# A change to a kernel

A Trainium2 kernel in Tile. Each change is traced through the code before it is run; then its result is given, and at the end why.

## The reference

~~~python
import jax, jax.numpy as jnp
from jax import lax
import numpy as np
D_MODEL = 1024
BATCH = 1
SEQ = 1024
DEPTH = 1
CHUNK = 64
N_PREV_CHUNKS = 8
BAND_CHUNKS = N_PREV_CHUNKS + 1
N_HEADS = 16
HEAD_DIM = 64
D_ATTN = N_HEADS * HEAD_DIM
D_CONV = D_MODEL
CONV_WIDTH = 3
MAX_REL = 256
D_FF = 4 * D_MODEL
N_BRANCHES = 2
EPS = 1e-6
NEG_INF = -1e30
kernel_name = "chunk_causal_hybrid_attn_shortconv_block"
def rms_norm(x, g):
    xf = x.astype(jnp.float32)
    y = xf * lax.rsqrt(jnp.mean(xf * xf, axis=-1, keepdims=True) + EPS)
    return (y * g.astype(jnp.float32)).astype(x.dtype)
def chunk_band(t):
    b, nc, c, h, dh = t.shape
    tp = jnp.pad(t, ((0, 0), (N_PREV_CHUNKS, 0), (0, 0), (0, 0), (0, 0)))
    band = jnp.stack([tp[:, o:o + nc] for o in range(BAND_CHUNKS)], axis=2)
    return band.reshape(b, nc, BAND_CHUNKS * c, h, dh)
def chunked_relpos_attention(q, k, v, q_norm_g, k_norm_g, rel_bias):
    b, s, _ = q.shape
    nc = s // CHUNK
    kw = BAND_CHUNKS * CHUNK
    q = rms_norm(q.reshape(b, nc, CHUNK, N_HEADS, HEAD_DIM), q_norm_g)
    k = rms_norm(k.reshape(b, nc, CHUNK, N_HEADS, HEAD_DIM), k_norm_g)
    v = v.reshape(b, nc, CHUNK, N_HEADS, HEAD_DIM)
    kb = chunk_band(k)
    vb = chunk_band(v)
    q_idx = jnp.arange(CHUNK)[:, None]
    k_idx = jnp.arange(kw)[None, :]
    dist = q_idx - k_idx + N_PREV_CHUNKS * CHUNK
    rel_idx = jnp.clip(dist, -MAX_REL, MAX_REL) + MAX_REL
    bias = rel_bias[:, rel_idx].astype(jnp.float32)
    key_chunk = jnp.arange(nc)[:, None] + (jnp.arange(kw) // CHUNK)[None, :] - N_PREV_CHUNKS
    valid = key_chunk >= 0
    scale = HEAD_DIM ** -0.5
    scores = jnp.einsum('bnqhd,bnkhd->bnhqk', q, kb).astype(jnp.float32) * scale
    scores = scores + bias[None, None]
    scores = jnp.where(valid[None, :, None, None, :], scores, NEG_INF)
    probs = jax.nn.softmax(scores, axis=-1).astype(vb.dtype)
    out = jnp.einsum('bnhqk,bnkhd->bnqhd', probs, vb)
    return out.reshape(b, s, D_ATTN)
def gated_short_conv(bg, cg, xc, conv_w, conv_b):
    s = xc.shape[1]
    u = cg * xc
    up = jnp.pad(u, ((0, 0), (CONV_WIDTH - 1, 0), (0, 0)))
    conv = conv_b + sum(conv_w[j] * up[:, j:j + s] for j in range(CONV_WIDTH))
    return bg * conv
def setup_inputs(seed: int = 0) -> dict:
    key = jax.random.key(seed)
    ks = jax.random.split(key, 20)
    f32 = jnp.float32
    d_in = 3 * D_ATTN + 3 * D_CONV
    return {
        "x": jax.random.normal(ks[0], (BATCH, SEQ, D_MODEL), f32),
        "norm1_g": 1.0 + 0.05 * jax.random.normal(ks[1], (D_MODEL,), f32),
        "w_in": jax.random.normal(ks[2], (D_MODEL, d_in), f32) * D_MODEL ** -0.5,
        "q_norm_g": 1.0 + 0.05 * jax.random.normal(ks[3], (HEAD_DIM,), f32),
        "k_norm_g": 1.0 + 0.05 * jax.random.normal(ks[4], (HEAD_DIM,), f32),
        "rel_bias": 0.5 * jax.random.normal(ks[5], (N_HEADS, 2 * MAX_REL + 1), f32),
        "conv_w": jax.random.normal(ks[6], (CONV_WIDTH, D_CONV), f32) * CONV_WIDTH ** -0.5,
        "conv_b": 0.02 * jax.random.normal(ks[7], (D_CONV,), f32),
        "w_attn_proj": jax.random.normal(ks[8], (D_ATTN, D_MODEL), f32) * D_ATTN ** -0.5,
        "w_conv_proj": jax.random.normal(ks[9], (D_CONV, D_MODEL), f32) * D_CONV ** -0.5,
        "w_gate": jax.random.normal(ks[10], (D_MODEL, N_BRANCHES * D_MODEL), f32) * D_MODEL ** -0.5,
        "b_gate": 0.02 * jax.random.normal(ks[11], (N_BRANCHES * D_MODEL,), f32),
        "w_out": jax.random.normal(ks[12], (D_MODEL, D_MODEL), f32) * D_MODEL ** -0.5,
        "norm2_g": 1.0 + 0.05 * jax.random.normal(ks[13], (D_MODEL,), f32),
        "w_up": jax.random.normal(ks[14], (D_MODEL, D_FF), f32) * D_MODEL ** -0.5,
        "w_down": jax.random.normal(ks[15], (D_FF, D_MODEL), f32) * D_FF ** -0.5,
    }
def reference(x, norm1_g, w_in, q_norm_g, k_norm_g, rel_bias, conv_w, conv_b,
              w_attn_proj, w_conv_proj, w_gate, b_gate, w_out, norm2_g, w_up, w_down):
    for _ in range(DEPTH):
        h = rms_norm(x, norm1_g)
        proj = jnp.einsum('bsd,de->bse', h, w_in)
        q, k, v, bg, cg, xc = jnp.split(
            proj,
            [D_ATTN, 2 * D_ATTN, 3 * D_ATTN,
             3 * D_ATTN + D_CONV, 3 * D_ATTN + 2 * D_CONV],
            axis=-1)
        y_attn = chunked_relpos_attention(q, k, v, q_norm_g, k_norm_g, rel_bias)
        y_conv = gated_short_conv(bg, cg, xc, conv_w, conv_b)
        y_attn = jnp.einsum('bse,ed->bsd', y_attn, w_attn_proj)
        y_conv = jnp.einsum('bse,ed->bsd', y_conv, w_conv_proj)
        gates = jax.nn.sigmoid(jnp.einsum('bsd,de->bse', h, w_gate) + b_gate)
        g_attn, g_conv = jnp.split(gates, 2, axis=-1)
        merged = g_attn * y_attn + g_conv * y_conv
        x = x + jnp.einsum('bsd,de->bse', merged, w_out)
        h2 = rms_norm(x, norm2_g)
        u = jnp.square(jax.nn.relu(jnp.einsum('bsd,df->bsf', h2, w_up)))
        x = x + jnp.einsum('bsf,fd->bsd', u, w_down)
    return x
_drawn_inputs = setup_inputs
def setup_inputs(seed=0):
    import zlib
    import numpy as np
    out = dict(_drawn_inputs(seed))
    spreads = {}
    factors = {'q_norm_g': 8.0, 'k_norm_g': 8.0, 'conv_b': 5.523, 'b_gate': 8.0}
    for name, (base, spread) in spreads.items():
        noise = np.random.default_rng([zlib.crc32(name.encode()), seed]).standard_normal(out[name].shape)
        drawn = base * np.exp(spread * noise) if base else spread * noise
        out[name] = __import__('jax').numpy.asarray(drawn.astype(out[name].dtype))
    for name, factor in factors.items():
        out[name] = (out[name] * factor).astype(out[name].dtype)
    return out
~~~

## The kernel

This version passes the check below. Parts that the changes do not touch are left out, as marked.

~~~python
from contextlib import ExitStack
import concourse.bass as bass
import concourse.tile as tile
from concourse import mybir
from concourse._compat import with_exitstack
from concourse.masks import make_identity
F32 = mybir.dt.float32
F32R = mybir.dt.float32r
AF = mybir.ActivationFunctionType
ALU = mybir.AluOpType
AX = mybir.AxisListType
PSUM = bass.MemoryType.PSUM
DRAM = bass.MemoryType.DRAM
P = 128
S = 1024
D = 1024
NH = 16
DH = 64
FF = 4096
NT = S // P
ND = D // P
HC = 512
EPS = 1e-6
NEG = -1e30
C_BG = 0
C_CW = 16
C_CB = 40
C_GQ = 48
C_GK = 49
C_G1 = 50
C_G2 = 58
NSV = 66
@with_exitstack
def block_kernel(ctx, tc, x, xt, wqkv, wcnv, wgate, wcp, wap, wout, wup, wdown,
# ... lines 35 to 43 stand in the diff
    make_identity(nc, ident)
    ones = const.tile([P, P], F32, name="ones")
    nc.gpsimd.memset(ones[:], 1.0)
    nhalf = const.tile([P, 4], F32, name="nhalf")
    nc.gpsimd.memset(nhalf[:], -0.5)
    gq8 = const.tile([P, 1], F32, name="gq8")
    nc.vector.tensor_scalar(gq8[:], sv[:, C_GQ:C_GQ + 1], DH ** -0.5, None, op0=ALU.mult)
    last = [None]
    def pin(ins):
        if last[0] is not None:
# ... lines 54 to 61 stand in the diff
        return (nc.scalar.copy(hi, src),
                nc.vector.tensor_tensor(lo, src, hi.bitcast(F32), op=ALU.subtract))
    def gate(ins):
        tc.add_manual_dep(ins.ins, last[0].ins.name, mybir.DependencyInfo(
            mybir.DependencyClass.NoSync, mybir.DependencyReason.DATA), reason="order")
        return ins
    def fetch_w(src, shape, name, pool=None):
        raw = (pool or wp[0]).tile([P] + shape, F32, name=f"r_{name}", tag="raw",
                                   bufs=2 if pool else wp[2])
        nc.sync.dma_start(raw[:], src)
        return raw
    def split_w(raw, name, gated=False):
        w = wp[0].tile([P, 2] + list(raw.shape[1:]), F32R, name=f"w_{name}", tag="w", bufs=wp[1])
        ins = split(w[:, 0], w[:, 1], raw[:])
        if gated:
            for i in ins:
                gate(i)
        return w
    def load_w(src, shape, name):
        return split_w(fetch_w(src, shape, name), name)
    def load_t(src, name):
        return [load_w(src[u], [4, P], f"{name}_{u}") for u in range(2)]
    def rstd(y, t, v):
        nc.gpsimd.tensor_tensor(y, v, nhalf[:, :v.shape[1]], op=ALU.pow)
# ... lines 86 to 92 stand in the diff
        return pool.tile([P, HC], F32, name=name, tag=tag)
    def t_stages(src, mov, evac, name, order=None):
        st = {}
        def load():
            st["w"] = load_t(src, name)
        def mm(c, kt):
# ... lines 99 to 123 stand in the diff
    attp = ExitStack()
# ... lines 125 to 134 stand in the diff
        for i in range(parts):
            nc.sync.dma_start(xg[:, i * n:(i + 1) * n], xt[st, :, i * n:(i + 1) * n])
        return xg
    def row_cut(xg, st, parts=1, gated=False):
        so = (st % 4) * P
        h = hT[st // 4]
        n = ND // parts
        for i in range(parts):
            k = slice(i * n, (i + 1) * n)
            g = sv[:, C_G1 + i * n:C_G1 + (i + 1) * n].unsqueeze(2).to_broadcast([P, n, P])
            ins = (nc.vector.tensor_tensor(xg[:, k], xg[:, k], g, op=ALU.mult),)
            ins += split(h[:, 0, k, so:so + P], h[:, 1, k, so:so + P], xg[:, k])
# ... lines 147 to 149 left out
    def row_scale(pool, sts):
        n, a = len(sts), sts[0]
        w = pool.tile([P, 4, 4], F32, name=f"rw{a}", tag="rw")
        ss, v, y, t = (w[:, i, :n] for i in range(4))
        for st in sts:
            xn = pool.tile([P, D], F32, name=f"xn{st}", tag="xn")
            nc.sync.dma_start(xn[:], x[st * P:(st + 1) * P, :])
            nc.scalar.activation(xn[:], xn[:], AF.Square, accum_out=w[:, 0, st - a:st - a + 1])
        nc.gpsimd.tensor_scalar(v, ss, 1.0 / D, EPS, op0=ALU.mult, op1=ALU.add)
        nc.gpsimd.tensor_scalar(rr[:, 1, a:a + n], v, EPS, None, op0=ALU.mult)
        rstd(y, t, v)
        nc.gpsimd.tensor_scalar(t, t, -0.5, 1.5, op0=ALU.mult, op1=ALU.add)
        nc.gpsimd.tensor_tensor(rr[:, 0, a:a + n], y, t, op=ALU.mult)
    PA = [slice(0, DH), slice(DH, P)]
    class Pair:
        pass
    def qkv_stages(p):
# ... lines 167 to 169 left out
        def fetch(u, pool=None):
            c.raw[u] = fetch_w(wqkv[p, u], [2, 384], f"q{p}_{u}", pool)
        def cut(u, gated=True):
            c.ws[u] = split_w(c.raw[u], f"q{p}_{u}", gated)
        def mm(st, dt):
            hf, s4 = st // 4, st % 4
            def go():
                if st == 0 and dt == 0:
                    c.vt = a1.tile([P, NT, 2, 2, DH], F32R, name=f"vt{p}", tag="vt")
                if s4 == 0 and dt == 0:
                    c.qn[hf] = a1.tile([P, 4, 2, P], F32, name=f"qn{p}_{hf}", tag="qn")
                if dt == 0:
                    c.ps = bank(f"psq{p}_{st}")
                def mms(kt, ps, first, end):
                    for i, j in ps:
                        matmul(c.ps[:, :384], hT[hf][:, i, kt, s4 * P:(s4 + 1) * P],
                               c.ws[kt // 2][:, j, kt % 2, :], first and (i, j) == (0, 0),
                               end and (i, j) == (1, 0))
# ... lines 188 to 197 left out
        def evac(st, ps):
            hf, s4 = st // 4, st % 4
            qk = ps[:, 0:256].rearrange("p (a b) -> p a b", a=4)
            sq = a1.tile([P, 4, DH], F32, name=f"sq{p}_{st}", tag="sq")
            w = a1.tile([P, 4, 4], F32, name=f"qw{p}_{st}", tag="qw")
            ss, v, y, t = (w[:, i, :] for i in range(4))
# ... lines 204 to 222 left out
        def tr_q(hf):
            def go():
                tq = pst.tile([P, HC], F32, name=f"tq{p}_{hf}", tag="tp")
                for s4 in range(4):
                    transpose(tq[:, s4 * P:(s4 + 1) * P], c.qn[hf][:, s4, 0, :])
                hl = a1.tile([P, 2, HC], F32R, name=f"qh{p}_{hf}", tag="qh", bufs=1)
                nc.scalar.activation(hl[:, 0], tq[:], AF.Copy, scale=gq8[:])
                nc.vector.scalar_tensor_tensor(hl[:, 1], tq[:], gq8[:], hl[:, 0].bitcast(F32),
                                               op0=ALU.mult, op1=ALU.subtract)
                c.qq[hf] = [a1.tile([P, 2, HC], F32R, name=f"q{t}{p}_{hf}", tag=f"q{t}")
                            for t in range(2)]
                for t in range(2):
                    for h in range(2):
                        for o in range(2):
                            nc.sync.dma_start(c.qq[hf][t][PA[o], h, :].bitcast(F32),
                                              hl[PA[h], t].bitcast(F32))
            return go
        def tr_k(hf):
            def go():
                tk = pst.tile([P, HC], F32, name=f"tk{p}_{hf}", tag="tp")
                for s4 in range(4):
                    transpose(tk[:, s4 * P:(s4 + 1) * P], c.qn[hf][:, s4, 1, :])
                kh = a1.tile([P, 2, HC], F32R, name=f"kh{p}_{hf}", tag="kh", bufs=1)
                gk = sv[:, C_GK:C_GK + 1]
                nc.scalar.activation(kh[:, 0], tk[:], AF.Copy, scale=gk)
                nc.vector.scalar_tensor_tensor(kh[:, 1], tk[:], gk, kh[:, 0].bitcast(F32),
                                               op0=ALU.mult, op1=ALU.subtract)
                k2 = c.k2[hf] = a1.tile([P, 2, HC], F32R, name=f"k2{p}_{hf}", tag="k2", bufs=3)
                for h in range(2):
                    for t in range(2):
                        nc.sync.dma_start(k2[PA[t], h, :].bitcast(F32), kh[PA[h], t].bitcast(F32))
            return go
        tiles = [[mm(st, dt) for dt in range(ND)] for st in range(NT)]
        return c, fetch, cut, tiles, [[tr_q(hf), tr_k(hf)] for hf in range(2)]
# ... lines 257 to 262 left out
        bt = biast[p, h] = a2.tile([P, 5 * P], F32, name=f"b{p}_{h}", tag="bias")
# ... lines 264 to 266 left out
    def unit_stages(p, c, m, h):
        lo = slice(h * DH, h * DH + DH)
        pr = {}
        def scores(b):
# ... lines 271 to 274 left out
            def go():
# ... lines 276 to 290 left out
                nc.vector.reciprocal(sm[:, 2:3], sm[:, 1:2])
                nc.vector.tensor_scalar(pw, pw, sm[:, 2:3], None, op0=ALU.mult)
                pr[b] = (pt, k0)
                if i == NT - 1:
                    load_bias(p + 1, h)
            return go
        j0 = max(0, 2 * m - 4)
        items = [(j, (0, 1)) for j in range(max(0, 2 * m - 3), 2 * m + 1)]
        if 2 * m - 4 >= 0:
            items.append((2 * m - 4, (0,)))
        items.append((2 * m + 1, (1,)))
        groups, n = [[]], 0
        for it in items:
            if n + len(it[1]) > 4:
                groups.append([])
                n = 0
            groups[-1].append(it)
            n += len(it[1])
        st = {"n": 0}
        def tr(g):
            def go():
                tp = pst.tile([P, HC], F32, name=f"tp{p}_{h}_{m}_{g}", tag="tp")
                n = 0
                for j, bs in groups[g]:
                    for b in bs:
                        src, k0 = pr[b]
                        transpose(tp[:, n * P:(n + 1) * P], src[:, j * P - k0:(j + 1) * P - k0])
                        n += 1
                pt = st[g] = a2.tile([P, 2, HC], F32R, name=f"pt{p}_{h}_{m}_{g}", tag="pt", bufs=3)
                split(pt[:, 0, :n * P], pt[:, 1, :n * P], tp[:, :n * P])
            return go
        def pv(g):
            def go():
                if g == 0:
                    st["av"] = psv.tile([P, 2 * P], F32, name=f"av{p}_{h}_{m}", tag="av")
# ... lines 326 to 333 left out
                    n += len(bs)
                if g == len(groups) - 1:
                    if m % 2 == 0 and h == 0:
                        c.ao = a2.tile([P, 4 * P], F32, name=f"ao{p}_{m}", tag="ao")
                    tm = a2.tile([DH, 2 * P], F32, name=f"tm{p}_{h}_{m}", tag="tm", bufs=1)
                    nc.scalar.copy(tm[:], av[DH:P, :])
# ... lines 340 to 346 stand in the diff
        vs = [pv(g) for g in range(k)] + [skip] * (3 - k)
        return [scores(0), scores(1)], ts, vs
    now = [0]
    due = {}
    def later(n, f):
        due.setdefault(now[0] + n, []).append(f)
# ... lines 353 to 356 left out
    def weave(main, fill):
        done = 0
        for n, f in enumerate(main):
# ... lines 360 to 365 left out
    def plan_weights(fetch, cut):
        for n, u, f in ((18, 0, fetch), (18, 1, fetch), (24, 0, cut), (32, 1, cut),
                        (38, 2, fetch), (38, 3, fetch), (60, 2, cut), (62, 3, cut)):
            later(n, lambda f=f, u=u: f(u))
    QN, VN = [7], [7]
    pairs = [qkv_stages(p) for p in range(NH // 2)]
    cur, fetch, cut, tiles, trs = pairs[0]
    with tc.tile_pool(name="ln1", bufs=2) as ln1:
        xs = {0: row_load(ln1, 0, 2)}
        for u in range(4):
            fetch(u, ln1 if u < 2 else None)
# ... lines 377 to 385 left out
        plan_weights(*pairs[1][1:3])
        banks = [(psmm, "mm")] * 2 + [(pst, "tp")] * 3 + [(psmm, "mm")] * 2 + [(psv, "av")]
        for st in range(NT):
            for n, f in enumerate(tiles[st]):
                f()
                if n == 0:
                    if st + 4 < NT:
                        xs[st + 4] = row_load(ln1, st + 4)
                    if st in (1, 3, 5):
                        row_scale(ln1, list(range(st + 2, min(st + 4, NT))))
                if n == 1 and st + 2 < NT:
# ... lines 397 to 403 left out
        banks = [(psmm, "mm")] * 2
    dg = [None]
    def diag(st):
        def go():
            if st == 0:
                dg[0] = a1.tile([P, NT, P], F32, name="dg", tag="qh", bufs=1)
            gate(nc.vector.tensor_scalar(dg[0][:, st, :], ident[:], rr[:, 0, st:st + 1], None,
                                         op0=ALU.mult))
        return go
    def spread_rows(c):
        def go():
            ps = pst.tile([P, HC], F32, name=f"rb{c}", tag="tp")
            for s4 in range(4):
                matmul(ps[:, s4 * P:(s4 + 1) * P], ones[:], dg[0][:, 4 * c + s4, :], True, True)
            nc.scalar.copy(rb[:, c * HC:(c + 1) * HC], ps[:])
        return go
    att2 = ExitStack()
# ... lines 421 to 432 stand in the diff
    NG = 5
    for p in range(NH // 2):
        nxt = None
        if p + 1 < NH // 2:
            nxt, fetch, cut, tiles, ntrs = pairs[p + 1]
            if p + 2 < NH // 2:
                plan_weights(*pairs[p + 2][1:3])
            fl = sum(tiles, [])
            fill = (fl[:10] + trs[1][:1] + fl[10:14] + trs[1][1:] + fl[14:42] + ntrs[0][:1]
                    + fl[42:46] + ntrs[0][1:] + fl[46:])
            if p == 0:
                for st in range(NT):
# ... lines 445 to 447 left out
        else:
            gs = sum([gate_stages(t) for t in range(NG)], [])
# ... lines 450 to 452 left out
        for m in range(4):
            for h in range(2):
                u = unit_stages(p, cur, m, h)
                if prev is not None:
# ... lines 457 to 459 left out
                    main += [u[0][0], skip, skip, u[0][1]] + [skip] * 4
                prev = u
        if nxt is None:
            t, v = prev[1], prev[2]
            main += [t[0], t[1], v[0], t[2], v[1], v[2]]
        weave(main, fill)
# ... lines 466 to 612 stand in the diff
    c = np.ascontiguousarray
# ... lines 614 to 624 stand in the diff
    sv = np.concatenate([
        g["b_gate"].reshape(16, P).T,
        g["conv_w"].reshape(24, P).T,
        g["conv_b"].reshape(8, P).T,
        np.tile(g["q_norm_g"], 2)[:, None],
        np.tile(g["k_norm_g"], 2)[:, None],
# ... lines 631 to 639 stand in the diff
    import concourse.bacc as _bacc
    from concourse.bass_utils import run_bass_kernel_spmd as _run
    nc = _bacc.Bacc("TRN2", target_bir_lowering=False, num_devices=1)
    arrays, args = {}, []
    for name, a in _layout(inputs).items():
        arrays[f"in_{name}_dram"] = a
        args.append(nc.dram_tensor(f"in_{name}_dram", a.shape, mybir.dt.from_np(a.dtype),
                                   kind="ExternalInput").ap())
    args.append(nc.dram_tensor("out_0_dram", (D, S), F32, kind="ExternalOutput").ap())
# ... lines 649 to 651 left out
    import numpy as np
    return np.ascontiguousarray(r.results[0]["out_0_dram"].T)[None]
~~~

## The check

Each version is built for the chip and then run in the instruction-level simulator with its race detector on. The run must end, and the outputs must be finite and agree with the reference within bounds. A version can fail by a data race, a semaphore race, a deadlock, NaN or inf, wrong values, a read of memory that it has not written, or a refusal by the build. The simulator fills memory that was never written with NaN and refuses most reads of bytes that still belong to an earlier tile. Tile gives a tile its slot at its first write; tiles of one tag take their slots in the order in which the code first writes them, while other ready work may be reordered; a deadlock over slots is found when the kernel is built.

## Change 1, to the kernel above

~~~diff
--- before.py
+++ after.py
@@ -35,9 +35,7 @@
                  biasw, svec, out):
     nc = tc.nc
     const = ctx.enter_context(tc.tile_pool(name="const", bufs=1))
-    apool = ctx.enter_context(tc.tile_pool(name="apool", bufs=2))
     dram = ctx.enter_context(tc.tile_pool(name="dram", bufs=1, space=DRAM))
-    psmm = ctx.enter_context(tc.tile_pool(name="psmm", bufs=2, space=PSUM))
     sv = const.tile([P, NSV], F32, name="sv")
     nc.scalar.dma_start(sv[:], svec)
     ident = const.tile([P, P], F32, name="ident")
@@ -54,8 +52,8 @@
             tc.add_manual_dep(ins.ins, last[0].ins.name, mybir.DependencyInfo(
                 mybir.DependencyClass.NoSync, mybir.DependencyReason.DATA), reason="order")
         last[0] = ins
-    def matmul(ps, lhsT, rhs, start, stop):
-        pin(nc.tensor.matmul(ps, lhsT, rhs, start=start, stop=stop))
+    def matmul(ps, lhsT, rhs, start, stop, chain=False):
+        pin(nc.tensor.matmul(ps, lhsT, rhs, start=start, stop=stop, skip_group_check=chain))
     def transpose(o, i):
         pin(nc.tensor.transpose(o, i, ident[:]))
     def split(hi, lo, src):
@@ -86,7 +84,6 @@
         nc.gpsimd.tensor_tensor(t, y, y, op=ALU.mult)
         nc.gpsimd.tensor_tensor(t, t, v, op=ALU.mult)
     turn = [0]
-    banks = [(psmm, "mm")] * 2
     def bank(name):
         pool, tag = banks[turn[0] % len(banks)]
         turn[0] += 1
@@ -99,25 +96,22 @@
             def go():
                 if kt == 0:
                     st[c] = bank(f"ps_{name}_{c}")
-                w = st["w"][kt // 4]
+                w = st["w"][kt % 2]
                 for n, (i, j) in enumerate(((0, 0), (1, 0), (0, 1))):
-                    matmul(st[c][:], w[:, i, kt % 4, :], mov[c][:, j, kt, :],
+                    matmul(st[c][:], w[:, i, kt // 2, :], mov[c][:, j, kt, :],
                            kt == 0 and n == 0, kt == ND - 1 and n == 2)
                 if kt == ND - 1:
                     evac(c, st[c])
             return go
         return load, [[mm(c, kt) for kt in range(ND)] for c in range(2)]
-    def t_layout(*a):
-        load, halves = t_stages(*a)
-        load()
-        for h in halves:
-            for f in h:
-                f()
-    def new_act(name):
-        return [apool.tile([P, 2, ND, HC], F32R, name=f"{name}{c}", tag="act") for c in range(2)]
-    hT = new_act("hT")
+    hpool = ExitStack()
+    apool = hpool.enter_context(tc.tile_pool(name="apool", bufs=2))
+    hT = [apool.tile([P, 2, ND, HC], F32R, name=f"hT{c}", tag="act") for c in range(2)]
     rr = const.tile([P, 2, NT], F32, name="rr")
     rb = const.tile([P, S], F32, name="rb")
+    psm = ExitStack()
+    psmm = psm.enter_context(tc.tile_pool(name="psmm", bufs=2, space=PSUM))
+    banks = [(psmm, "mm")] * 2
     att = ExitStack()
     a1 = att.enter_context(tc.tile_pool(name="a1", bufs=2))
     wp = (a1, 6, 2)
@@ -125,10 +119,14 @@
     pst = attp.enter_context(tc.tile_pool(name="pst", bufs=3, space=PSUM))
     pss = attp.enter_context(tc.tile_pool(name="pss", bufs=1, space=PSUM))
     psv = attp.enter_context(tc.tile_pool(name="psv", bufs=1, space=PSUM))
-    aoD = [[dram.tile([P, HC], F32, name=f"aoD{p}_{c}") for c in range(2)]
-           for p in range(NH // 2)]
+    aoD = [dram.tile([P, S], F32, name=f"aoD{p}") for p in range(NH // 2)]
     gD = [dram.tile([P, S], F32, name=f"gD{t}") for t in range(16)]
     mcD = [dram.tile([P, S], F32, name=f"mcD{t}") for t in range(ND)]
+    yD = [dram.tile([P, S], F32, name=f"yD{t}") for t in range(ND)]
+    mD = [dram.tile([P, S], F32, name=f"mD{t}") for t in range(ND)]
+    x2D = [dram.tile([P, S], F32, name=f"x2D{t}") for t in range(ND)]
+    h2D = [dram.tile([P, S], F32, name=f"h2D{t}") for t in range(ND)]
+    uD = [dram.tile([P, S], F32, name=f"uD{t}") for t in range(FF // P)]
     def row_load(pool, st, parts=1):
         xg = pool.tile([P, ND, P], F32, name=f"xt{st}", tag="xt", bufs=4)
         n = ND // parts
@@ -340,7 +338,7 @@
                     nc.vector.tensor_tensor(c.ao[lo, (m % 2) * 2 * P:(m % 2 + 1) * 2 * P],
                                             av[0:DH, :], tm[:], op=ALU.add)
                     if m % 2 and h:
-                        nc.sync.dma_start(aoD[p][m // 2][:], c.ao[:])
+                        nc.sync.dma_start(aoD[p][:, (m // 2) * HC:(m // 2 + 1) * HC], c.ao[:])
             return go
         k = len(groups)
         ts = [tr(g) for g in range(k)] + [skip] * (3 - k)
@@ -421,12 +419,13 @@
     a2 = att2.enter_context(tc.tile_pool(name="a2", bufs=2, side="right"))
     for h in range(2):
         load_bias(0, h)
+    gp = (a1, "sq", 2)
     def gate_stages(t):
         def ev(c, ps):
-            g = a1.tile([P, HC], F32, name=f"gp{t}_{c}", tag="sq")
+            g = gp[0].tile([P, HC], F32, name=f"gp{t}_{c}", tag=gp[1], bufs=gp[2])
             nc.vector.tensor_tensor(g[:], ps[:], rb[:, c * HC:(c + 1) * HC], op=ALU.mult)
             nc.sync.dma_start(gD[t][:, c * HC:(c + 1) * HC], g[:])
-        load, halves = t_stages(wgate[t], hT, ev, f"g{t}")
+        load, halves = t_stages(wgate[t // 2, 2 * (t % 2):2 * (t % 2) + 2], hT, ev, f"g{t}")
         halves[0][0] = (lambda f: lambda: (load(), f()))(halves[0][0])
         return halves[0] + halves[1]
     prev = None
@@ -466,147 +465,349 @@
         cur, trs = nxt, ntrs
     att2.close()
     attp.close()
-    wpool = ctx.enter_context(tc.tile_pool(name="wpool", bufs=2, side="right"))
-    psx = ctx.enter_context(tc.tile_pool(name="psx", bufs=6, space=PSUM))
-    banks = [(psx, "x")] * 3 + [(psmm, "mm")] + [(psx, "x")] * 3 + [(psmm, "mm")]
-    for t in range(NG, 16):
-        if t == NG + 2:
-            wp = (wpool, 7, 2)
-        for f in gate_stages(t):
-            f()
     att.close()
-    acc = [[None] * 2 for _ in range(ND)]
-    with tc.tile_pool(name="bpool", bufs=2) as bpool:
-        yc = [bpool.tile([P, 2, ND, HC], F32R, name=f"yc{c}", tag="b") for c in range(2)]
-        with tc.tile_pool(name="cv", bufs=1) as cv:
-            rb2 = cv.tile([P, S], F32, name="rb2")
-            nc.vector.tensor_tensor(rb2[:], rb[:], rb[:], op=ALU.mult)
-            for t in range(ND):
-                cs = cv.tile([P, S], F32, name=f"cs{t}", tag="cs")
-                u = cv.tile([P, S + 2], F32, name=f"u{t}", tag="u")
-                y = cv.tile([P, S], F32, name=f"y{t}", tag="y")
-                def ev_c(c, ps):
-                    cc = slice(c * HC, (c + 1) * HC)
-                    nc.vector.tensor_tensor(cs[:, cc], ps[:], rb2[:, cc], op=ALU.mult)
-                def ev_x(c, ps):
-                    nc.vector.tensor_tensor(u[:, 2 + c * HC:2 + (c + 1) * HC], ps[:],
-                                            cs[:, c * HC:(c + 1) * HC], op=ALU.mult)
-                def ev_b(c, ps):
-                    yy = y[:, c * HC:(c + 1) * HC]
-                    nc.vector.tensor_tensor(yy, ps[:], yy, op=ALU.mult)
-                    split(yc[c][:, 0, t, :], yc[c][:, 1, t, :], yy)
-                t_layout(wcnv[1, t], hT, ev_c, f"c{t}")
-                nc.gpsimd.memset(u[:, 0:2], 0.0)
-                t_layout(wcnv[2, t], hT, ev_x, f"x{t}")
-                cw = [sv[:, C_CW + 8 * j + t:C_CW + 8 * j + t + 1] for j in range(3)]
-                nc.vector.tensor_scalar(y[:], u[:, 2:], cw[2], sv[:, C_CB + t:C_CB + t + 1],
-                                        op0=ALU.mult, op1=ALU.add)
-                for j in (1, 0):
-                    nc.vector.scalar_tensor_tensor(y[:], u[:, j:j + S], cw[j], y[:],
-                                                   op0=ALU.mult, op1=ALU.add)
-                nc.vector.tensor_tensor(y[:], y[:], rb[:], op=ALU.mult)
-                t_layout(wcnv[0, t], hT, ev_b, f"b{t}")
-        aoT = new_act("aoT")
-        with tc.tile_pool(name="mg", bufs=2) as mg:
-            for p in range(NH // 2):
-                for c in range(2):
-                    a = mg.tile([P, HC], F32, name=f"a{p}_{c}", tag="a")
-                    nc.sync.dma_start(a[:], aoD[p][c][:])
-                    split(aoT[c][:, 0, p, :], aoT[c][:, 1, p, :], a[:])
-            def gate_of(t, c):
-                g = mg.tile([P, HC], F32, name=f"gl{t}_{c}", tag="gl")
-                nc.sync.dma_start(g[:], gD[t][:, c * HC:(c + 1) * HC])
-                nc.scalar.activation(g[:], g[:], AF.Sigmoid, bias=sv[:, C_BG + t:C_BG + t + 1])
-                return g
-            for t in range(ND):
-                def ev(c, ps, t=t):
-                    g = gate_of(ND + t, c)
-                    nc.vector.tensor_tensor(g[:], ps[:], g[:], op=ALU.mult)
-                    nc.sync.dma_start(mcD[t][:, c * HC:(c + 1) * HC], g[:])
-                t_layout(wcp[t], yc, ev, f"cp{t}")
-            mT = [bpool.tile([P, 2, ND, HC], F32R, name=f"mT{c}", tag="b") for c in range(2)]
-            for t in range(ND):
-                def ev(c, ps, t=t):
-                    g = gate_of(t, c)
-                    mc = mg.tile([P, HC], F32, name=f"mc{t}_{c}", tag="mc")
-                    nc.sync.dma_start(mc[:], mcD[t][:, c * HC:(c + 1) * HC])
-                    nc.vector.tensor_tensor(g[:], ps[:], g[:], op=ALU.mult)
-                    nc.vector.tensor_tensor(g[:], g[:], mc[:], op=ALU.add)
-                    split(mT[c][:, 0, t, :], mT[c][:, 1, t, :], g[:])
-                t_layout(wap[t], aoT, ev, f"ap{t}")
-        h2T = new_act("h2T")
-        apl = ctx.enter_context(tc.tile_pool(name="apl", bufs=1, side="right"))
-        rb2 = rb
-        ssq = [apl.tile([P, HC], F32, name=f"ssq{c}") for c in range(2)]
-        for t in range(ND):
-            def ev(c, ps, t=t):
-                a = acc[t][c] = apl.tile([P, HC], F32, name=f"acc{t}_{c}")
+    psm.close()
+    ps8 = ctx.enter_context(tc.tile_pool(name="ps8", bufs=8, space=PSUM))
+    js = [ctx.enter_context(tc.tile_pool(name="jsa", bufs=2, side="right")), None]
+    wk = ctx.enter_context(tc.tile_pool(name="wk", bufs=1, side="right"))
+    banks = [(ps8, "x")]
+    wp = (wk, 7, 5)
+    class Work:
+        def __init__(self, name, e, stg, tt, side="right"):
+            self.stack, self.n = ExitStack(), (e, stg, tt)
+            self.pool = self.stack.enter_context(tc.tile_pool(name=name, bufs=1, side=side))
+        def e(self, name):
+            return self.pool.tile([P, HC], F32, name=name, tag="e", bufs=self.n[0])
+        def stg(self, name):
+            return self.pool.tile([P, S], F32, name=name, tag="stg", bufs=self.n[1])
+        def tt(self, name):
+            return self.pool.tile([P, HC], F32, name=name, tag="tt", bufs=self.n[2])
+    bw = Work("bwa", 4, 4, 4)
+    PROD = {1: ("a11", 0), 2: ("a12", 1), 3: ("s4", 2), 4: ("a22", 6), 5: ("s1", 3),
+            6: ("s2", 4), 7: ("s3", 5)}
+    ORDER = (1, 2, 6, 7, 5, 4, 3)
+    def etile(name):
+        return bw.e(name)
+    def slot(j, name, fetch):
+        b = []
+        for r in range(2):
+            src = bw.stg(f"b{name}{j}_{r}")
+            fetch(src[:], 2 * j + r)
+            b.append([src[:, cols(c)] for c in range(2)])
+        o = js[j // 2].tile([P, 7, 2, HC], F32R, name=f"o{name}{j}", tag="js")
+        def put(i, x):
+            split(o[:, i, 0, :], o[:, i, 1, :], x)
+        def minus(i, x, y):
+            t = bw.tt(f"t{name}{j}_{i}")
+            nc.gpsimd.tensor_tensor(t[:], x, y, op=ALU.subtract)
+            put(i, t[:])
+            return t[:]
+        put(0, b[0][0])
+        t1 = minus(3, b[0][1], b[0][0])
+        put(1, b[1][0])
+        t2 = minus(4, b[1][1], t1)
+        put(2, b[1][1])
+        minus(5, b[1][1], b[0][1])
+        minus(6, b[1][0], t2)
+        return o
+    def from_dram(tiles, first=0):
+        return lambda dst, kt: nc.sync.dma_start(dst, tiles[first + kt][:])
+    def cols(c):
+        return slice(c * HC, (c + 1) * HC)
+    def weights(src, name):
+        a = {}
+        for n, k in enumerate(("a11", "a12", "a21", "a22")):
+            a[k] = fetch_w(src[n], [4, P], f"{name}_{k}")
+        w = {i: split_w(a[PROD[i][0]], f"{name}_{i}") for i in (1, 2)}
+        for k, x, y, op in (("s1", "a21", "a22", ALU.add), ("s2", "s1", "a11", ALU.subtract),
+                            ("s3", "a11", "a21", ALU.subtract), ("s4", "a12", "s2", ALU.subtract)):
+            if k in ("s1", "s2"):
+                a[k] = wk.tile([P, 4, P], F32, name=f"{name}_{k}", tag="ss", bufs=2)
+            else:
+                a[k] = a[{"s3": "a21", "s4": "a12"}[k]]
+            nc.gpsimd.tensor_tensor(a[k][:], a[x][:], a[y][:], op=op)
+        for i in ORDER[2:]:
+            w[i] = split_w(a[PROD[i][0]], f"{name}_{i}")
+        return w
+    def mms(ps, w, o, i, j, start, stop, chain):
+        x = o[j]
+        for n, (u, v) in enumerate(((0, 0), (1, 0), (0, 1))):
+            matmul(ps[:], w[i][:, u, j, :], x[:, PROD[i][1], v, :], start and n == 0,
+                   stop and n == 2, chain)
+    def snap(ps, name):
+        e = etile(name)
+        nc.scalar.copy(e[:], ps[:])
+        return e
+    def product(src, o, name, ev, wide=False, between=None):
+        w = weights(src, name)
+        if not wide:
+            a = bank(f"pa_{name}")
+            def whole(ps, i, start, stop):
+                for j in range(4):
+                    mms(ps, w, o, i, j, start and j == 0, stop and j == 3, True)
+            whole(a, 1, True, True)
+            if ev.sums:
+                ev.add(0, 0, a, True, False)
+            else:
+                s1 = snap(a, f"s1_{name}")
+            c = bank(f"pc_{name}")
+            whole(c, 2, True, True)
+            if ev.sums:
+                ev.add(0, 0, c, False, True)
+            else:
+                ev.put(0, 0, c, s1)
+            whole(a, 6, False, True)
+            if ev.sums:
+                ev.add(1, 0, a, True, False)
+            else:
+                u2 = snap(a, f"u2_{name}")
+            b = bank(f"pb_{name}")
+            whole(b, 7, True, True)
+            if ev.sums:
+                ev.add(1, 1, b, True, False)
+            else:
+                s7 = snap(b, f"s7_{name}")
+            whole(a, 5, False, True)
+            if ev.sums:
+                ev.add(1, 1, a, False, True)
+            else:
+                ev.put(1, 1, a, s7)
+            whole(b, 4, False, True)
+            if ev.sums:
+                ev.add(1, 0, b, False, True)
+            else:
+                ev.put(1, 0, b, u2)
+            whole(a, 3, False, True)
+            if ev.sums:
+                ev.add(0, 1, a, True, True)
+            else:
+                ev.put(0, 1, a, None)
+            return
+        ps = {}
+        for j in range(4):
+            for i in ORDER:
+                if j == 0:
+                    ps[i] = bank(f"p{i}_{name}")
+                mms(ps[i], w, o, i, j, j == 0, j == 3, False)
+            if between:
+                between(j)
+        s1 = snap(ps[1], f"s1_{name}")
+        if ev.sums:
+            ev.add(0, 0, ps[2], True, False)
+            ev.add(0, 0, s1, False, True)
+        else:
+            ev.put(0, 0, ps[2], s1)
+        u2, u4 = etile(f"u2_{name}"), etile(f"u4_{name}")
+        nc.vector.tensor_tensor(u2[:], ps[6][:], s1[:], op=ALU.add)
+        nc.vector.tensor_tensor(u4[:], ps[5][:], u2[:], op=ALU.add)
+        nc.vector.tensor_tensor(u2[:], ps[7][:], u2[:], op=ALU.add)
+        for (r, cc), p, e in (((0, 1), 3, u4), ((1, 0), 4, u2)):
+            if ev.sums:
+                ev.add(r, cc, ps[p], True, False)
+                ev.add(r, cc, e, False, True)
+            else:
+                ev.put(r, cc, ps[p], e)
+        if ev.sums:
+            ev.add(1, 1, ps[7], True, False)
+            ev.add(1, 1, u4, False, True)
+        else:
+            ev.put(1, 1, ps[7], u4)
+    class Put:
+        sums = False
+        def __init__(self, put):
+            self.put = put
+    class Add:
+        sums = True
+        def __init__(self, add):
+            self.add = add
+    def value(out, ps, e):
+        if e is None:
+            nc.scalar.copy(out, ps[:])
+        else:
+            nc.vector.tensor_tensor(out, ps[:], e[:], op=ALU.add)
+    def phase(jobs, o, nxt):
+        made = [None] * 4
+        def build(j):
+            if nxt:
+                made[j] = nxt(j)
+        for n, (src, name, ev) in enumerate(jobs):
+            first, end = n == 0, n == len(jobs) - 1
+            product(src, o, name, ev, first or end, build if end else None)
+        return made
+    def fetch_h(d, kt):
+        nc.sync.dma_start(d.rearrange("p (s q) -> p s q", s=NT),
+                          xt[:, :, kt, :].rearrange("s p q -> p s q"))
+        nc.vector.scalar_tensor_tensor(d, d, sv[:, C_G1 + kt:C_G1 + kt + 1], rb[:],
+                                       op0=ALU.mult, op1=ALU.mult)
+    ho = [None] * 4
+    for j in range(2):
+        ho[j] = slot(j, "h", fetch_h)
+    gp = (bw.pool, "e", bw.n[0])
+    for f in gate_stages(NG):
+        f()
+    hpool.close()
+    js[1] = ctx.enter_context(tc.tile_pool(name="jsb", bufs=2))
+    for j in range(2, 4):
+        ho[j] = slot(j, "h", fetch_h)
+    def gate_job(i):
+        def put(r, c, ps, e):
+            g = etile(f"gp{i}_{r}{c}")
+            value(g[:], ps, e)
+            nc.sync.dma_start(gD[2 * i + r][:, cols(c)], g[:])
+        return wgate[i], f"g{i}", Put(put)
+    cvs = ExitStack()
+    cv = cvs.enter_context(tc.tile_pool(name="cv", bufs=1))
+    def conv_jobs(i):
+        st = {}
+        def put_c(r, c, ps, e):
+            if "u" not in st:
+                st["u"] = cv.tile([P, 2, S + 2], F32, name=f"u{i}", tag="u")
+                nc.gpsimd.memset(st["u"][:, :, 0:2], 0.0)
+            value(st["u"][:, r, 2 + c * HC:2 + (c + 1) * HC], ps, e)
+        def put_x(r, c, ps, e):
+            u = st["u"][:, r, 2 + c * HC:2 + (c + 1) * HC]
+            if e is None:
+                nc.vector.tensor_tensor(u, ps[:], u, op=ALU.mult)
+            else:
+                nc.vector.tensor_tensor(e[:], ps[:], e[:], op=ALU.add)
+                nc.gpsimd.tensor_tensor(u, e[:], u, op=ALU.mult)
+            st["n"] = st.get("n", 0) + 1
+            if st["n"] == 4:
+                y = st["y"] = cv.tile([P, 2, S], F32, name=f"y{i}", tag="y")
+                for q in range(2):
+                    t = 2 * i + q
+                    cw = [sv[:, C_CW + 8 * n + t:C_CW + 8 * n + t + 1] for n in range(3)]
+                    nc.scalar.activation(y[:, q], st["u"][:, q, 2:], AF.Identity, scale=cw[2],
+                                         bias=sv[:, C_CB + t:C_CB + t + 1])
+                    for n in (1, 0):
+                        nc.vector.scalar_tensor_tensor(y[:, q], st["u"][:, q, n:n + S], cw[n],
+                                                       y[:, q], op0=ALU.mult, op1=ALU.add)
+        def put_b(r, c, ps, e):
+            y = st["y"][:, r, cols(c)]
+            if e is None:
+                nc.vector.tensor_tensor(y, ps[:], y, op=ALU.mult)
+            else:
+                nc.vector.tensor_tensor(e[:], ps[:], e[:], op=ALU.add)
+                nc.gpsimd.tensor_tensor(y, e[:], y, op=ALU.mult)
+            nc.sync.dma_start(yD[2 * i + r][:, cols(c)], y)
+        return [(wcnv[k, i], f"{n}{i}", Put(f))
+                for k, n, f in ((1, "c", put_c), (2, "x", put_x), (0, "b", put_b))]
+    jobs = [gate_job(3)] + sum([conv_jobs(i) for i in range(4)], [])
+    jobs += [gate_job(i) for i in range(4, 8)]
+    yo = phase(jobs, ho, lambda j: slot(j, "y", from_dram(yD)))
+    cvs.close()
+    bw.stack.close()
+    bw = Work("bwb", 4, 3, 4)
+    xws = ExitStack()
+    xw = xws.enter_context(tc.tile_pool(name="xw", bufs=1))
+    def gate_of(t, c):
+        g = xw.tile([P, HC], F32, name=f"gl{t}_{c}", tag="gl", bufs=4)
+        nc.sync.dma_start(g[:], gD[t][:, cols(c)])
+        nc.scalar.activation(g[:], g[:], AF.Sigmoid, bias=sv[:, C_BG + t:C_BG + t + 1])
+        return g
+    def cp_job(i):
+        def put(r, c, ps, e):
+            t = 2 * i + r
+            g = gate_of(ND + t, c)
+            if e is None:
+                nc.vector.tensor_tensor(g[:], ps[:], g[:], op=ALU.mult)
+            else:
+                nc.vector.tensor_tensor(e[:], ps[:], e[:], op=ALU.add)
+                nc.gpsimd.tensor_tensor(g[:], e[:], g[:], op=ALU.mult)
+            nc.sync.dma_start(mcD[t][:, cols(c)], g[:])
+        return wcp[i], f"cp{i}", Put(put)
+    ao = phase([cp_job(i) for i in range(4)], yo, lambda j: slot(j, "a", from_dram(aoD)))
+    def ap_job(i):
+        def put(r, c, ps, e):
+            t = 2 * i + r
+            g = gate_of(t, c)
+            mc = xw.tile([P, HC], F32, name=f"mc{t}_{c}", tag="mc", bufs=2)
+            nc.sync.dma_start(mc[:], mcD[t][:, cols(c)])
+            if e is None:
+                nc.vector.tensor_tensor(g[:], ps[:], g[:], op=ALU.mult)
+            else:
+                nc.vector.tensor_tensor(e[:], ps[:], e[:], op=ALU.add)
+                nc.vector.tensor_tensor(g[:], e[:], g[:], op=ALU.mult)
+            nc.vector.tensor_tensor(g[:], g[:], mc[:], op=ALU.add)
+            nc.sync.dma_start(mD[t][:, cols(c)], g[:])
+        return wap[i], f"ap{i}", Put(put)
+    mo = phase([ap_job(i) for i in range(4)], ao, lambda j: slot(j, "m", from_dram(mD)))
+    ssq = xw.tile([P, S], F32, name="ssq")
+    sp = xw.tile([P, S], F32, name="sp")
+    nc.vector.tensor_scalar(sp[:], rb[:], 1.0, None, op0=ALU.add)
+    nc.vector.reciprocal(sp[:], sp[:])
+    nc.vector.tensor_tensor(sp[:], sp[:], rb[:], op=ALU.mult)
+    def out_job(i):
+        blocks = {}
+        def block(r, c):
+            if (r, c) not in blocks:
+                t = 2 * i + r
+                a = blocks[r, c] = xw.tile([P, HC], F32, name=f"x{t}_{c}", tag="gl", bufs=4)
                 nc.sync.dma_start(a.rearrange("p (s q) -> p s q", s=4),
-                                    xt[4 * c:4 * c + 4, :, t, :].rearrange("s p q -> p s q"))
-                nc.vector.tensor_tensor(a[:], ps[:], a[:], op=ALU.add)
-                g2 = sv[:, C_G2 + t:C_G2 + t + 1]
-                hi = h2T[c][:, 0, t, :]
-                nc.scalar.activation(hi, a[:], AF.Copy, scale=g2)
-                nc.vector.scalar_tensor_tensor(h2T[c][:, 1, t, :], a[:], g2, hi.bitcast(F32),
-                                               op0=ALU.mult, op1=ALU.subtract)
+                                  xt[4 * c:4 * c + 4, :, t, :].rearrange("s p q -> p s q"))
+            return blocks[r, c]
+        def add(r, c, x, first, end):
+            t, a = 2 * i + r, block(r, c)
+            nc.vector.tensor_tensor(a[:], x[:], a[:], op=ALU.add)
+            if end:
+                nc.sync.dma_start(x2D[t][:, cols(c)], a[:])
+                h = etile(f"h{t}_{c}")
+                nc.vector.scalar_tensor_tensor(h[:], a[:], sv[:, C_G2 + t:C_G2 + t + 1],
+                                               sp[:, cols(c)], op0=ALU.mult, op1=ALU.mult)
+                nc.sync.dma_start(h2D[t][:, cols(c)], h[:])
                 if t == 0:
-                    nc.scalar.square(ssq[c][:], a[:])
+                    nc.scalar.square(ssq[:, cols(c)], a[:])
                 else:
-                    sq = apl.tile([P, HC], F32, name=f"sq{t}_{c}", tag="sq2")
+                    sq = xw.tile([P, HC], F32, name=f"sq{t}_{c}", tag="mc", bufs=2)
                     nc.scalar.square(sq[:], a[:])
-                    nc.vector.tensor_tensor(ssq[c][:], ssq[c][:], sq[:], op=ALU.add)
-            t_layout(wout[t], mT, ev, f"o{t}")
-    def mean_square(c):
+                    nc.gpsimd.tensor_tensor(ssq[:, cols(c)], ssq[:, cols(c)], sq[:], op=ALU.add)
+        return wout[i], f"o{i}", Add(add)
+    h2o = phase([out_job(i) for i in range(4)], mo, lambda j: slot(j, "n", from_dram(h2D)))
+    def up_job(i):
+        def put(r, c, ps, e):
+            t = 2 * i + r
+            if e is None:
+                e = etile(f"ur{t}_{c}")
+                nc.scalar.copy(e[:], ps[:])
+            else:
+                nc.vector.tensor_tensor(e[:], ps[:], e[:], op=ALU.add)
+            nc.vector.scalar_tensor_tensor(e[:], e[:], 0.0, e[:], op0=ALU.max, op1=ALU.mult)
+            nc.sync.dma_start(uD[t][:, cols(c)], e[:])
+        return wup[i], f"u{i}", Put(put)
+    uo = phase([up_job(i) for i in range(16)], h2o, lambda j: slot(j, "u0", from_dram(uD)))
+    ms = rb
+    for c in range(2):
         ps = bank(f"ss2_{c}")
-        cc = slice(c * HC, (c + 1) * HC)
-        matmul(ps[:], ones[:], ssq[c][:], True, True)
-        nc.vector.tensor_scalar(rb2[:, cc], ps[:], 1.0 / D, EPS, op0=ALU.mult, op1=ALU.add)
-        nc.vector.reciprocal(rb2[:, cc], rb2[:, cc])
-    with tc.tile_pool(name="mlp", bufs=2) as mlp:
-        NK = FF // 256
-        def up(k):
-            ut = mlp.tile([P, 2, 2, S], F32R, name=f"ut{k}", tag="ut")
-            def ev(f):
-                def go(c, ps):
-                    q = mlp.tile([P, HC], F32, name=f"rq{k}_{f}_{c}", tag="rq")
-                    cc = slice(c * HC, (c + 1) * HC)
-                    nc.vector.scalar_tensor_tensor(q[:], ps[:], 0.0, rb2[:, cc],
-                                                   op0=ALU.max, op1=ALU.mult)
-                    nc.vector.tensor_tensor(q[:], ps[:], q[:], op=ALU.mult)
-                    split(ut[:, 0, f, cc], ut[:, 1, f, cc], q[:])
-                return go
-            s = [t_stages(wup[2 * k + f], h2T, ev(f), f"u{k}_{f}") for f in range(2)]
-            for f in range(2):
-                s[f][0]()
-            for c in range(2):
-                for f in range(2):
-                    for n, g in enumerate(s[f][1][c]):
-                        g()
-                        if k == 0 and c == 0 and n == 3:
-                            mean_square(f)
-            return ut
-        def down(k, ut):
-            wd = [[load_w(wdown[2 * k + f, n], [4, P], f"d{k}_{f}_{n}") for f in range(2)]
-                  for n in range(2)]
-            for t in range(ND):
-                for c in range(2):
-                    ps = bank(f"pd{k}_{t}_{c}")
-                    cc = slice(c * HC, (c + 1) * HC)
-                    m = 0
-                    for f in range(2):
-                        for i, j in ((0, 0), (1, 0), (0, 1)):
-                            matmul(ps[:], wd[t // 4][f][:, i, t % 4, :], ut[:, j, f, cc],
-                                   m == 0, m == 5)
-                            m += 1
-                    a = acc[t][c]
-                    nc.vector.tensor_tensor(a[:], ps[:], a[:], op=ALU.add)
-                    if k == NK - 1:
-                        nc.sync.dma_start(out[t * P:(t + 1) * P, cc], a[:])
-        ut = up(0)
-        for k in range(NK):
-            nxt = up(k + 1) if k + 1 < NK else None
-            down(k, ut)
-            ut = nxt
+        matmul(ps[:], ones[:], ssq[:, cols(c)], True, True)
+        m = ms[:, cols(c)]
+        nc.vector.tensor_scalar(m, ps[:], 1.0 / D, EPS, op0=ALU.mult, op1=ALU.add)
+        for _ in range(2):
+            nc.vector.tensor_tensor(m, m, sp[:, cols(c)], op=ALU.mult)
+        nc.vector.reciprocal(m, m)
+    xws.close()
+    bw.stack.close()
+    bw = Work("bwc", 2, 2, 2)
+    accp = ctx.enter_context(tc.tile_pool(name="accp", bufs=1))
+    acc = [accp.tile([P, S], F32, name=f"acc{t}") for t in range(ND)]
+    def down_job(k, i):
+        def add(r, c, x, first, end):
+            t = 2 * i + r
+            a = acc[t][:, cols(c)]
+            if k == 0 and first:
+                nc.scalar.copy(a, x[:])
+            else:
+                nc.vector.tensor_tensor(a, x[:], a, op=ALU.add)
+            if k == 3 and end:
+                x2 = etile(f"xr{t}_{c}")
+                nc.sync.dma_start(x2[:], x2D[t][:, cols(c)])
+                nc.vector.tensor_tensor(a, a, ms[:, cols(c)], op=ALU.mult)
+                nc.vector.tensor_tensor(a, a, x2[:], op=ALU.add)
+                nc.sync.dma_start(out[t * P:(t + 1) * P, cols(c)], a)
+        return wdown[k, i], f"d{k}_{i}", Add(add)
+    for k in range(4):
+        nxt = (lambda j, k=k: slot(j, f"u{k + 1}", from_dram(uD, 8 * k + 8))) if k < 3 else None
+        uo = phase([down_job(k, i) for i in range(4)], uo, nxt)
+    bw.stack.close()
 def _layout(inputs):
     import numpy as np
     g = {k: np.asarray(v) for k, v in inputs.items()}
@@ -614,11 +815,11 @@
     w_in = g["w_in"]
     w = w_in[:, :3072].reshape(4, 2, P, 3, 8, P).transpose(4, 0, 2, 1, 3, 5)
     wqkv = c(w).reshape(8, 4, P, 2, 384)
-    def units(a):
-        n = a.shape[1] // P
-        return c(a.reshape(2, 4, P, n, P).transpose(3, 0, 2, 1, 4))
-    wcnv = np.stack([units(w_in[:, 3072 + 1024 * i:4096 + 1024 * i]) for i in range(3)])
-    wdown = c(g["w_down"].reshape(32, P, 2, 4, P).transpose(0, 2, 1, 3, 4))
+    def pairs(a):
+        n = a.shape[1] // 256
+        return c(a.reshape(4, 2, P, n, 2, P).transpose(3, 4, 1, 2, 0, 5)).reshape(n, 4, P, 4, P)
+    wcnv = np.stack([pairs(w_in[:, 3072 + 1024 * i:4096 + 1024 * i]) for i in range(3)])
+    wdown = np.stack([pairs(g["w_down"][1024 * i:1024 * i + 1024]) for i in range(4)])
     xt = c(g["x"][0].reshape(8, P, 8, P).transpose(0, 3, 2, 1))
     idx = np.clip(np.arange(P)[:, None] - np.arange(5 * P)[None, :] + 512, -256, 256) + 256
     biasw = c(g["rel_bias"][:, idx])
@@ -631,9 +832,9 @@
         g["norm1_g"].reshape(8, P).T,
         g["norm2_g"].reshape(8, P).T], axis=1)
     return {
-        "x": c(g["x"][0]), "xt": xt, "wqkv": wqkv, "wcnv": c(wcnv), "wgate": units(g["w_gate"]),
-        "wcp": units(g["w_conv_proj"]), "wap": units(g["w_attn_proj"]),
-        "wout": units(g["w_out"]), "wup": units(g["w_up"]), "wdown": wdown,
+        "x": c(g["x"][0]), "xt": xt, "wqkv": wqkv, "wcnv": c(wcnv), "wgate": pairs(g["w_gate"]),
+        "wcp": pairs(g["w_conv_proj"]), "wap": pairs(g["w_attn_proj"]),
+        "wout": pairs(g["w_out"]), "wup": pairs(g["w_up"]), "wdown": c(wdown),
         "biasw": biasw, "svec": c(sv),
     }
 def kernel(**inputs):
~~~

### Trace

1. The diff in order.
- `apool` and `psmm` move from `ctx` to `hpool` and `psm`.
- `matmul` gains `chain`, passed as `skip_group_check`.
- `t_stages` indexes weights by `kt % 2` and `kt // 2`. `t_layout` and `new_act` go.
- `aoD` becomes one [P, S] DRAM tile per pair. `yD`, `mD`, `x2D`, `h2D` and `uD` are new DRAM tiles.
- The `aoD` store takes a column slice. `gate_stages` takes its pool from `gp` and a slice of `wgate`.
- The tail becomes seven-product block multiplication: `ps8` with 8 banks, `jsa`, `jsb`, `wk`, `Work` pools (`e`, `stg`, `tt`), `slot`, `weights`, `product`, `phase` and the job makers.
- `_layout` replaces `units` with `pairs`, for `wdown` too.

2. Layout. `pairs` reshapes to (j, kr, p, n, rc, q) and transposes to (n, rc, kr, p, j, q), so plane 2*rc+kr is weight block A[rc][kr] and K-tile is 2j+kr. In `gate_stages(t)`, planes `2 * (t % 2)` onward are kr 0 and 1. `w = st["w"][kt % 2]` with `kt // 2` selects K-tile kt: kt=0 is (0,0), kt=5 is (1,2), kt=7 is (1,3). `slot` reads `2 * j + r`, the same order. The indices agree.

3. Are the seven products right? The slot planes are B11, B21, B22, T1=B12-B11, T2=B22-T1, T3=B22-B12 and B21-T2. The weight sums are s1=a21+a22, s2=s1-a11, s3=a11-a21 and s4=a12-s2. In the wide path C11=P1+P2; u2=P6+P1; u4=u2+P5; u2 becomes u2+P7; C12=P3+u4; C21=P4+u2; C22=P7+u4. The sign of P4 is carried by B21-T2. All are the standard identities.
In the narrow path bank a holds P1, then P1+P6, then +P5, then +P3. Bank b holds P7, then P7+P4. The puts give C22=a+s7, C21=b+u2 and C12=a. These agree too. s3 overwrites a21 after s1 has read it, and s4 overwrites a12 after `w[2]` is split from it.

4. Chained accumulation: `whole(a, 6, False, True)` adds onto a bank read by a copy. The Trainium skill's PSUM page lets a synchronised read fall inside a group; a matmul without the first flag adds where the bit is set. Product 1 wrote all 512 columns of that bank alone, so every bit is set. Closed.

5. PSUM space: the old pools, 2+3+2+1 banks, close with `attp.close()` and `psm.close()` before `ps8` takes 8 banks. The wide path uses seven live banks of eight.

6. SBUF in the conv phase, bytes per partition. One `js` tile is 7*2*512*4=28672, and four give 114688. `wk`: 7*4096+5*2048+2*2048=43008. `bwa`: 8192+16384+8192=32768. `cv`: 8208+8192=16400. Constants: 264+512+512+16+4+64+4096=5468. The total is 212332, against about 208 KiB. Rounding each small tile to 32 bytes adds under 100. With `xw` 20480 and `bwb` 28672 the total is 212316; with `bwc` 16384 and `accp` 32768, also 212316. Tight, but within the limit.

7. Slots of `e` in `bwc`, only two. At k=3, wide job: s1 and x2 for (0,0), then u2 after x2 is done, then u4 after s1's last read. Next, x2 for (0,1) finds u2 and u4 live. Does that lock? u2's release needs only `ev.add(1, 0, ...)`, which touches another `acc` block and needs no x2, so it can go ahead. No cycle among the printed dependencies.

8. Scaling: `fetch_h` applies `rb`, so the gate and conv puts rightly drop it. `sp` multiplies h2, and `ms` becomes 1/(m*sp*sp), undoing the squared factor. `ms = rb` is overwritten after `sp` is formed. Closed.

9. Operands: the new GpSimd operations (`tensor_tensor` on `e`, `tt`, `a[k]`, `ssq`) all use SBUF. PSUM reads stay on Vector and Scalar, one PSUM input each. DMAs use DRAM and SBUF only.

10. Who writes the DRAM tiles that `slot` fetches, before the fetch? `phase` passes `build` as `between` for the last job. In `product` the wide loop runs `if between:` / `between(j)` for j=0..3, and only after that loop come `s1 = snap(...)` and the `ev.put` calls. So all four new slots are traced before the last job's outputs are stored.
- `yo`: the last job is `gate_job(7)`, which writes `gD`; all `yD` stores come from earlier jobs. Safe.
- `ao`: reads `aoD`, finished in the attention phase. Safe.
- `mo`: jobs are `ap_job(0..3)`, and `ap_job(i)` stores `mD[2 * i + r]`. Job 0 stores 0 and 1, job 2 stores 4 and 5, job 3 stores 6 and 7. During job 3, `build(0)` fetches 0 and 1, `build(2)` fetches 4 and 5, all stored. `build(3)` calls `slot(3, "m", ...)`, whose `fetch(src[:], 2 * j + r)` issues `nc.sync.dma_start(dst, tiles[first + kt][:])` on `mD[6]` and `mD[7]`.

11. Could an earlier line have written those two tiles? The only store to `mD` is in `ap_job`'s `put`, and the store for t=6 or 7 occurs after the loop in that same `product` call. Could dependency tracking delay the fetch? Tracking orders a read after writes already traced. Here none exists, so the later store is ordered after the read instead. The fetch therefore takes DRAM bytes that nothing has written. No reordering repairs it.

12. The same fault recurs in `h2o`: `out_job(3)` writes `h2D[6]` and `h2D[7]` after `build(3)` fetched them. For `uo`, the last job writes `uD[30]` and `uD[31]` while the slots read 0..7, so that is safe. In the `down` phases `uD` is already complete.

13. Weighing: the arithmetic, banks, space and slots hold on the printed lines. The early fetch of `mD[6]` and `mD[7]` is certain on every schedule and is met first. The expected first failure is the read of never-written memory.

Verdict before the run: it reads memory that it has not written, or goes out of bounds (chance of passing: 4 in 100).

### Result

The version produced NaN or inf.

~~~text
NonfiniteError: mD6_141 has 131072 nan elements, 100%
~~~

## Trying a fix

Steps 10 to 12 found it: `mD6_141`, all 131072 elements NaN, is `mD[6]` read by `build(3)` before its stores; `h2D` likewise. Step 3 missed another fault: wide products reuse `s1` and `u4` after `put` overwrites them. Fetch slot 3 last, and preserve both sums.

~~~diff
--- before.py
+++ after.py
@@ -596,10 +596,12 @@
             ev.add(0, 0, ps[2], True, False)
             ev.add(0, 0, s1, False, True)
-        else:
-            ev.put(0, 0, ps[2], s1)
         u2, u4 = etile(f"u2_{name}"), etile(f"u4_{name}")
         nc.vector.tensor_tensor(u2[:], ps[6][:], s1[:], op=ALU.add)
         nc.vector.tensor_tensor(u4[:], ps[5][:], u2[:], op=ALU.add)
         nc.vector.tensor_tensor(u2[:], ps[7][:], u2[:], op=ALU.add)
+        if not ev.sums:
+            ev.put(0, 0, ps[2], s1)
+            u7 = etile(f"u7_{name}")
+            nc.scalar.copy(u7[:], u4[:])
         for (r, cc), p, e in (((0, 1), 3, u4), ((1, 0), 4, u2)):
             if ev.sums:
@@ -612,5 +614,5 @@
             ev.add(1, 1, u4, False, True)
         else:
-            ev.put(1, 1, ps[7], u4)
+            ev.put(1, 1, ps[7], u7)
     class Put:
         sums = False
@@ -633,5 +635,7 @@
         for n, (src, name, ev) in enumerate(jobs):
             first, end = n == 0, n == len(jobs) - 1
-            product(src, o, name, ev, first or end, build if end else None)
+            product(src, o, name, ev, first or end,
+                    (lambda j: build(j) if j < 3 else None) if end else None)
+        build(3)
         return made
     def fetch_h(d, kt):
~~~

The last job stores only tiles 6 and 7, so slots 0 to 2 stay early and slot 3 follows every store. `s1` is consumed after `u2` is formed, and `u7` keeps a clean copy for (1, 1). Wide puts hold at most four `e` tiles, which `bwa` and `bwb` have; no pool grows. The two-slot `bwc` path keeps its order. The remaining risk is that tight `e` rotation at `k == 3`, or an accuracy bound not reached before. Chance of passing: 85 in 100.

The patched version passed the check.

The pass confirms the patched version as a whole; it was not run on a chip, and neither repair was tested alone. The patch cures both faults. It gives up the place of `build(3)` inside the last job in all phases, also where its source is complete. "The last job stores only tiles 6 and 7" holds for `mD` and `h2D`; `up_job(15)` stores `uD[30]` and `uD[31]`. Among the wide products, `put` overwrites the sums only in those of `cp_job`, `ap_job` and `up_job`; `put_x` and `put_b` overwrite `e` too, but run only in narrow products.

## Why change 1 failed

The rule comes from the kernel's code and its tracked dependencies: a read is ordered after the writes traced before it, and a write traced later is ordered after the read. Before the change, `mT` and `h2T` stayed in SBUF and the next product was traced after their writes. A chip would be harmed: the recorded order makes it compute with whatever DRAM held.

The second rule also comes from the code: a sum that a helper may overwrite must have no later reader that needs the old value. `nc.vector.tensor_tensor(e[:], ps[:], e[:], op=ALU.add)` broke it in wide products of `cp_job`, `ap_job` and `up_job`. It adds P2 to `s1` before `u2` reads it, and P3 to `u4` before C22 reads it. No run showed this fault by itself. The narrow path was safe, since `s1`, `u2` and `s7` each have one reader there.

The trace in hindsight. The verdict named the fault that the run showed, as NaN. Steps 10 and 11 decided it and hold. Step 12's `h2D` twin is real, but the message does not show it; the patched version has neither.

Step 3 is false for wide in-place jobs: "u2=P6+P1" and "C22=P7+u4". After `ev.put(0, 0, ps[2], s1)`, `s1` in `cp_job` and `ap_job` holds P1+P2, so `u2` becomes P6+P1+P2. After the (0,1) put, `u4` holds P3 more, so C22 gains P3. `up_job` clamps and squares them as well.

For that reason step 13 is false about the arithmetic in "the arithmetic, banks, space and slots hold". The version did build and reach the simulator, so space and slots did hold. Step 6's 212332 and 212316 recount exactly. The patched version forms `u2` and `u4` before the first put and gives C22 a copy, `u7`.

To carry over. When a change prefetches the next phase's operands inside the current phase's last job, compare which tiles that job stores with which ones each prefetch reads, in trace order. When a helper may overwrite its operand in place, check every later read of that operand.
